# Transformer layer with differential and sparse attention and product-key experts

A Trainium2 kernel in Tile, and a series of changes to it. Each change is traced through the code, then its result is given.

The kernel streams weight and expert tiles of 128 by 2048 values through the three-slot `strm` pool. It splits each into a high and a low F32R part and multiplies both on the tensor engine into PSUM. `run_units` walks one list of such units, while generator jobs for attention, top-k, gates, expert lists and single experts are advanced by `pump` between unit steps, paced by a cost model in `clk`. Waits between jobs go through keys in `keep`, such as `("act", part, b)`, and through the unit counter `pos["k"]`. SBUF pools are opened and closed by phase, so that `ls`, `gp`, `yp` and `ex` reuse the space left by the attention and top-k pools, and recorded tile dependencies order the engines and DMAs.

## The inputs

The reference program's inputs, by name, type and shape:

~~~text
x: float32 [1, 256, 2048]
w_in: float32 [1, 2048, 5456]
w_o: float32 [1, 2048, 2048]
lambda_q1: float32 [1, 64]
lambda_k1: float32 [1, 64]
lambda_q2: float32 [1, 64]
lambda_k2: float32 [1, 64]
subln_g: float32 [1, 128]
ln1_g: float32 [1, 2048]
ln1_b: float32 [1, 2048]
peer_wq: float32 [1, 2048, 2048]
peer_k1: float32 [1, 128, 128]
peer_k2: float32 [1, 128, 128]
peer_u: float32 [1, 16384, 2048]
peer_v: float32 [1, 16384, 2048]
ln2_g: float32 [1, 2048]
ln2_b: float32 [1, 2048]
~~~

## The kernel

This version passes the check below. Parts that the changes do not touch are left out, as marked.

~~~python
from contextlib import ExitStack
import numpy as np
import concourse.bass as bass
import concourse.tile as tile
from concourse import mybir
from concourse._compat import with_exitstack
from concourse.masks import make_identity
F32 = mybir.dt.float32
F32R = mybir.dt.float32r
BF16 = mybir.dt.bfloat16
F16 = mybir.dt.float16
I32 = mybir.dt.int32
U32 = mybir.dt.uint32
AF = mybir.ActivationFunctionType
OP = mybir.AluOpType
AX = mybir.AxisListType
P = 128
S = 256
D = 2048
NK = D // P
NH = 8
NIDX = 16
ALPHA = 2.0 ** 0.25
EPS = 1e-5
NEG = -1.0e30
GONE = -3.0e38
TOPK = 64
LAM_INIT = 0.2
GSCALE = 2.0 ** 15
DIFF_SCALE = 64.0 ** -0.5
DSA_SCALE = 128.0 ** -0.5
IDX_SCALE = (64.0 ** -0.5) * (16.0 ** -0.5)
SLOPES = [float(np.float32(2.0 ** (-8.0 * k / 16.0))) for k in range(1, 17)]
SL_DIFF, SL_DSA = SLOPES[0::2], SLOPES[1::2]
RSQRT_MAGIC = float(0x5F3759DF)
STAIR = [(0, 1, 16), (1, 1, 8), (2, 1, 5), (3, 1, 4), (4, 1, 3), (5, 3, 2), (8, 8, 1)]
NCAND = 50
NEXP = 128
NGRP = 32
NOLD = 28
NS = 15
NC, LC0, LC1, LCS = 57, 48, 8, 38
ND, LD0, LD1, LDS = 24, 18, 5, 13
TAIL = 8
PADROW = P * NEXP
ASK = ([("C", q) for q in range(4)] + [("S0", q) for q in range(NS // 3)] + [("C", q) for q in range(4, 7)]
       + [("S1", q) for q in range(NS // 3)] + [("C", q) for q in range(7, -(-NC // 3))]
       + [("D", q) for q in range(-(-ND // 3))])
CUTS = [12, 27, 36, 51, 3 * (len(ASK) - -(-ND // 3)), 3 * len(ASK)]
SLACK = 6000.0
SLACK_TOPK = 2000.0
SLACK_GATE = 2500.0
SLACK_VALUES = 12000.0
POOL_SHARE = 640
GAP = 100.0
def _free(a):
    n = 1
    for d in a.shape[1:]:
        n *= d
    return n
class Paced:
    def __init__(self, eng, name, clk, done):
        self.eng, self.name, self.clk, self.done = eng, name, clk, done
    def cost(self, op, aps, kw):
        n = max(_free(a) for a in aps)
        if self.name == "PE":
            if op == "transpose":
                return 109.0
            return _free(aps[0]) / 2.2 * (4 if aps[1].dtype == F32 else 1) + 3
        if self.name == "ACT":
            return 0.833 * n + (300 if "accum_out" in kw else 210)
        if self.name == "DVE":
            if op == "match_replace":
                n += 16
            if op in ("tensor_scalar", "tensor_copy"):
                n /= 2 if any(a.dtype == F32 for a in aps if _free(a) > 1) else 4
            elif op == "tensor_tensor" and all(a.dtype == F16 for a in aps):
                n /= 2
            return (n + 66) / 0.96
        return n * (2.08 if op == "tensor_tensor" else 4.17) + 230
    def __getattr__(self, op):
        f = getattr(self.eng, op)
        if "dma" in op:
            return f
        def call(*a, **k):
# ... lines 86 to 88 left out
            if self.name != "PE" or aps[1].dtype == F32:
                for z in aps[1:]:
                    w = self.done.get((z.name, z.offset))
                    if w is None:
                        w = self.done.get(z.name, (0.0, None))
                    t = max(t, w[0] + (130.0 if w[1] == self.name else 60.0))
            t += self.cost(op, aps, k)
            c[self.name] = t
# ... lines 97 to 102 left out
def layer_kernel(ctx: ExitStack, tc: tile.TileContext, xT, x, win, wo, wq, ut, un, v, lams, sublng,
# ... lines 104 to 107 left out
    PE, ACT, DVE, POOL = (Paced(e, n, clk, done_at) for e, n in ((nc.tensor, "PE"), (nc.scalar, "ACT"),
                                                       (nc.vector, "DVE"), (nc.gpsimd, "POOL")))
    SP = nc.sync
    ctx.enter_context(tc.manual_schedule())
    const = ctx.enter_context(tc.tile_pool(name="const", bufs=1))
    strm = ctx.enter_context(tc.tile_pool(name="strm", bufs=3))
    xp = ctx.enter_context(tc.tile_pool(name="xp", bufs=1))
    pa = ctx.enter_context(tc.tile_pool(name="pa", bufs=4, space=bass.MemoryType.PSUM))
    pb = ctx.enter_context(tc.tile_pool(name="pb", bufs=4, space=bass.MemoryType.PSUM))
    dram = ctx.enter_context(tc.tile_pool(name="dram", bufs=1, space=bass.MemoryType.DRAM))
    def psA():
        return pa.tile([P, 512], F32, name="psa", tag="a")
    def psB():
        return pb.tile([P, 512], F32, name="psb", tag="b")
    def split(h, l, src):
        ACT.copy(h, src)
        DVE.tensor_tensor(l, src, h.bitcast(F32), op=OP.subtract)
    def rsqrt_newton(pool, y, xin, n, tag):
        yi = y.bitcast(I32)
        t = pool.tile([P, n], F32, name=tag + "t", tag=tag + "t")
# ... lines 128 to 135 left out
    def dma_unit():
        k = st["dma"]
        if k < len(units):
            st["dma"] = k + 1
            u = units[k]
            u["raw"] = strm.tile([P, D], F32, name="raw", tag="raw")
            if "part" in u:
                gather(u["raw"], un if u["kind"] == "C" else v, column(vidx, u["part"], u["b"]))
            else:
                SP.dma_start(u["raw"], u["src"])
    def column(index, part, b):
        c = 3 * ASK.index((part, b // 3)) + b % 3
        while keep.get("known", 0) <= c:
            pump()
        return index[:, c:c + 1]
    def gather(dst, src, index):
        nc.gpsimd.indirect_dma_start(dst, None, src, bass.IndirectOffsetOnAxis(ap=index, axis=0))
    def split_half(k, i):
# ... lines 154 to 156 left out
        if i == 0:
            u["h"] = strm.tile([P, D], F32R, name="wh", tag="wh")
            u["l"] = strm.tile([P, D], F32R, name="wl", tag="wl")
        c = slice(i * (D // 2), (i + 1) * (D // 2))
        h, l, raw = u["h"][:, c], u["l"][:, c], u["raw"][:, c]
        if u["kind"] == "S":
            while ("act", u["part"], u["b"]) not in keep:
                pump()
            a = acts[:, u["s"]:u["s"] + 1]
            ACT.activation(h, raw, AF.Copy, scale=a)
            DVE.scalar_tensor_tensor(l, raw, a, h.bitcast(F32), op0=OP.mult, op1=OP.subtract)
            return
        n = D // 2 - (POOL_SHARE if n_wo <= k < n_u else 0)
        ACT.copy(h, raw)
        DVE.tensor_tensor(l[:, :n], raw[:, :n], h[:, :n].bitcast(F32), op=OP.subtract)
        if n < D // 2:
            POOL.tensor_tensor(l[:, n:], raw[:, n:], h[:, n:].bitcast(F32), op=OP.subtract)
    def turn_quarter(k, q):
        u = units[k]
        if q == 0:
            u["h"] = strm.tile([P, D], F32R, name="wh", tag="wh")
            u["l"] = strm.tile([P, D], F32R, name="wl", tag="wl")
# ... lines 179 to 183 left out
    def split_ahead(k, s):
        if k + 1 < len(units) and units[k + 1]["kind"] == "C":
            turn_quarter(k + 1, s)
        for at, ahead, i in units[k]["at"]:
            if at == s and k + ahead < len(units) and units[k + ahead]["kind"] != "C":
                split_half(k + ahead, i)
    jobs = []
    def start(gen):
        jobs.append([0.0, gen])
    def pump(slack=None):
        for j in list(jobs):
            if slack is not None:
                if max(clk["ACT"], clk["DVE"]) > clk["PE"] + slack:
                    break
# ... lines 198 to 200 left out
            try:
                wait = next(j[1]) or 0.0
                j[0] = max(clk["step"], clk["PE"] if wait > 0 else 0.0) + wait + GAP
            except StopIteration:
                jobs.remove(j)
    later = []
    def do_later():
        for f in later:
            f()
        later.clear()
    def drain():
        do_later()
        while jobs:
            pump()
    def level():
        t = max(clk[e] for e in ("PE", "ACT", "DVE", "POOL"))
        clk.update({e: t for e in ("PE", "ACT", "DVE", "POOL")})
    pos = {"k": 0}
    AHEAD_DMA = 4
    def run_units(upto, slack=SLACK):
        while pos["k"] < upto:
            k = pos["k"]
            if k == 0:
                load_first()
                for _ in range(2):
                    dma_unit()
                for i in range(2):
                    split_half(1, i)
            if k == 2:
                load_consts()
            if k == 4:
                make_consts()
            u = units[k]
            clk["now"] = clk["PE"]
            n_late = len(later)
            for s, _ in enumerate(u["use"](u)):
                if s == 0:
                    while st["dma"] <= min(k + AHEAD_DMA - 1, len(units) - 1):
                        dma_unit()
                    if "acts" in keep:
                        load_a(k + 3)
                if s == 1 and "acts" in keep:
                    split_a(k + 1)
                split_ahead(k, s)
                for f in later[:n_late]:
                    f()
                del later[:n_late]
                pump(slack)
                clk["now"] = clk["PE"]
                n_late = len(later)
            pos["k"] = k + 1
    BOTH = ((0, 2, 0), (2, 2, 1))
    def add_unit(src, use, at=BOTH, kind="W", **more):
        units.append({"src": src, "use": use, "at": at, "kind": kind, **more})
        return len(units)
    xx = xp.tile([P, NK, 2, S], F32R, name="xx")
    xh, xl = xx[:, :, 0], xx[:, :, 1]
    ident = const.tile([P, P], F32, name="ident")
    make_identity(nc, ident)
    zero = const.tile([P, P], F32R, name="zero")
    g08 = const.tile([P, 1], F32, name="g08")
    g1T = const.tile([P, NK], F32, name="g1T")
    b1T = const.tile([P, NK], F32, name="b1T")
    kT = const.tile([P, 2, P], F32, name="kT")
    lam = const.tile([P, 1], F32, name="lam")
    zd = dram.tile([S, D], F32, name="zd")
    x1d = dram.tile([S, D], F32, name="x1d")
    gtab = dram.tile([PADROW + P, S], F32, name="gtab")
    hd = dram.tile([NOLD * P, S], F32, name="hd")
    cdr = dram.tile([P, NC, S], F32, name="cdr")
    adr = dram.tile([PADROW, S], F32, name="adr")
    mixstack = ExitStack()
    mix = mixstack.enter_context(tc.tile_pool(name="mix", bufs=1))
    mh = mix.tile([P, NK, S], F32R, name="mh")
    ml = mix.tile([P, NK, S], F32R, name="ml")
    attstack = ExitStack()
    att = attstack.enter_context(tc.tile_pool(name="att", bufs=1))
    dist = att.tile([P, 3 * P], F32, name="dist")
    cm = att.tile([P, 3 * P], F32, name="cm")
    selm = att.tile([P, 3 * P], F32, name="selm")
    isc = att.tile([P, 3 * P], F32, name="isc")
    iwn = att.tile([P, 2, NIDX], F32, name="iwn")
    ikd = att.tile([P, S], F32, name="ikd")
    skT = att.tile([P, S], F32, name="skT")
    svn = att.tile([P, 2, P], F32, name="svn")
    dvn = att.tile([P, 2, 2, 512], F32, name="dvn")
    lamt = att.tile([P, 4, 64], F32, name="lamt")
    lams2 = att.tile([P, 2], F32, name="lams2")
    def load_consts():
        SP.dma_start(lamt, bass.AP(tensor=lams.tensor, offset=lams.offset, ap=[[0, P], [64, 4], [1, 64]]))
        SP.dma_start(g08, sublng)
        SP.dma_start(g1T, ln1gT)
        SP.dma_start(b1T, ln1bT)
        SP.dma_start(kT[:, 0], k1T)
        SP.dma_start(kT[:, 1], k2T)
# ... lines 296 to 308 left out
    def load_first():
        xr = [strm.tile([P, D], F32, name="raw", tag="raw") for _ in range(2)]
        raw = strm.tile([P, D], F32, name="raw", tag="raw")
        u = units[0]
        u["raw"] = raw
        u["h"] = strm.tile([P, D], F32R, name="wh", tag="wh")
        u["l"] = strm.tile([P, D], F32R, name="wl", tag="wl")
# ... lines 316 to 348 left out
    def fold(dst, ps):
        t = const.tile([P, S], F32, name="ev", tag="ev", bufs=2)
        ACT.copy(t, ps[:, S:])
        DVE.tensor_tensor(dst, ps[:, :S], t, op=OP.add)
    def project(done):
        def use(u):
            ps = psA()
            for q in range(4):
                mm_block(u, ps, q)
                if q == 3:
                    done(ps)
                yield
        return use
# ... lines 362 to 380 left out
    def transposed_pair(dst3, src, scale=None):
        ps = psB()
        for t in range(2):
            PE.transpose(ps[:, t * P:(t + 1) * P], src[:, t * P:(t + 1) * P], ident)
        ACT.copy(dst3, ps[:, :S].rearrange("p (t c) -> p t c", t=2))
# ... lines 386 to 395 left out
    def job_index(b, iqT, ik0):
        yield
        p2 = [psB(), psB()]
        for c in range(2):
            r = slice(64 * c, 64 * c + 64)
            k = ik0 if c == 0 else ikd
            PE.matmul(p2[c][:, 0:P], iqT[r, 0:P], k[r, 0:P], start=True, stop=True)
            PE.matmul(p2[c][:, P:3 * P], iqT[r, P:S], k[r, :], start=True, stop=True)
        yield
        rl = att.tile([P, 2, 3 * P], F32, name="rl", tag="rl", bufs=2)
# ... lines 406 to 408 left out
        for c in range(2):
            hh = 2 * b + c
            for t, o in TILES:
                if hh == 0:
                    DVE.tensor_scalar(isc[:, o], rl[:, c, o], iwn[:, t, hh:hh + 1], None, op0=OP.mult)
                else:
                    DVE.scalar_tensor_tensor(isc[:, o], rl[:, c, o], iwn[:, t, hh:hh + 1], isc[:, o],
                                             op0=OP.mult, op1=OP.add)
            yield
        keep["nidx"] = keep.get("nidx", 0) + 1
    def job_select():
        while keep.get("nidx", 0) < 8:
            yield
        DVE.tensor_tensor(isc, isc, cm, op=OP.add)
        yield
        m8 = att.tile([P, 2, 8], F32, name="m8", tag="m8")
# ... lines 425 to 433 left out
    TILES = ((0, slice(0, P)), (1, slice(P, 3 * P)))
    def to_mixed(c, ps):
        ACT.copy(mh[:, c], ps)
        DVE.tensor_tensor(ml[:, c], ps, mh[:, c].bitcast(F32), op=OP.subtract)
    def wT_of(w):
        ps = psB()
        for i in range(3):
            PE.transpose(ps[:, i * P:(i + 1) * P], w[:, i * P:(i + 1) * P], ident)
        wt = att.tile([P, 3, P], F32, name="wt", tag="wt", bufs=3)
        return ps, wt
    def bias_tile(slope, m):
        b = att.tile([P, 3 * P], F32, name="bias", tag="bias", bufs=4)
        POOL.tensor_scalar(b, dist, -slope, None, op0=OP.mult)
        POOL.tensor_tensor(b, b, m, op=OP.add)
        return b
    def job_dsa(h, sqT):
# ... lines 450 to 457 left out
        lg = att.tile([P, 2, 3 * P], F32, name="lg", tag="lg", bufs=4)
        sm = att.tile([P, 8], F32, name="sm", tag="sm", bufs=4)
# ... lines 460 to 482 left out
    def job_diff(h, dqT, dkT):
# ... lines 484 to 491 left out
        lg = att.tile([P, 2, 3 * P], F32, name="lg", tag="lg", bufs=4)
        sm = att.tile([P, 16], F32, name="smd", tag="smd", bufs=4)
# ... lines 494 to 525 left out
        on = att.tile([P, 2, P], F32, name="on", tag="on", bufs=3)
# ... lines 527 to 529 left out
        rs = att.tile([P, 4], F32, name="rs", tag="rs", bufs=4)
# ... lines 531 to 543 left out
    def evac(tag, bufs, then):
        def done(ps):
            b = att.tile([P, S], F32, name=tag, tag=tag, bufs=bufs)
            fold(b, ps)
            then(b)
        return done
    keep = {}
    def got_ik(b):
        keep["ik"] = b
        start(job_ik(b))
    def got_iq(b, i):
        start(job_index(i, b, keep["ik"]))
        if i == 7:
            start(job_select())
    def got_sv(b):
        def job():
            yield
            transposed_pair(svn, b)
            yield
        start(job())
    n = 0
    def win_unit():
        nonlocal n
        n += 1
        return win[n - 1]
# ... lines 569 to 587 left out
    KORD = [8, 10, 12, 14, 0, 2, 4, 6]
# ... lines 589 to 605 left out
    def use_wo(cb, kp):
        def use(u):
            if kp == 0:
                for t in range(2):
                    for d in range(2):
                        acc[cb, t, d] = psA() if cb == 0 else psB()
            for t in range(2):
                wo_mm(u, cb, kp, t, cb == 0 and kp == 7)
                yield
                yield
        return use
    def use_wo_early(kp):
        def use(u):
# ... lines 619 to 621 left out
            if kp == 7:
# ... lines 623 to 625 left out
                for k in (6, 7):
                    wo_mm(keep["wo", k], 1, k, 1, False)
                    yield
            for _ in range(1 if kp == 7 else 3):
                yield
        return use
# ... lines 632 to 656 left out
    def ln_stats(pool, t):
        mv[t] = pool.tile([P, 2], F32, name="mv", tag=f"mv{t}")
        rstd[t] = r = pool.tile([P, 4], F32, name="rstd", tag=f"rstd{t}")
        v, y, m, w = (r[:, i:i + 1] for i in range(4))
        DVE.bn_aggr(out=mv[t], in_=bst[t])
        DVE.tensor_scalar(v, mv[t][:, 1:2], EPS, None, op0=OP.add)
        DVE.tensor_scalar(y.bitcast(I32), v.bitcast(I32), 1, None, op0=OP.logical_shift_right)
        DVE.tensor_scalar(m, v, -0.5, None, op0=OP.mult)
        DVE.tensor_scalar(y.bitcast(I32), y.bitcast(I32), -1.0, RSQRT_MAGIC, op0=OP.mult, op1=OP.add)
        for _ in range(3):
            DVE.scalar_tensor_tensor(w, y, m, y, op0=OP.mult, op1=OP.mult)
            DVE.scalar_tensor_tensor(y, w, 1.5, y, op0=OP.add, op1=OP.mult)
    def ln1_z(t, q):
        c = slice(q * 512, (q + 1) * 512)
        DVE.tensor_scalar(rt[t][:, c], rt[t][:, c], mv[t][:, 0:1], rstd[t][:, 1:2], op0=OP.subtract, op1=OP.mult)
    def ln1_x(t, q):
        ps = psA()
        x1 = ln.tile([P, 4, P], F32, name="x1q", tag="x1q", bufs=4)
# ... lines 675 to 682 left out
    def ln1_hl(t, q, x1):
        ts, c = slice(t * P, (t + 1) * P), slice(4 * q, 4 * q + 4)
        if t == 0:
            ACT.copy(xh[:, c, ts], x1)
            POOL.tensor_tensor(xl[:, c, ts], x1, xh[:, c, ts].bitcast(F32), op=OP.subtract)
            return
        DVE.tensor_copy(xh[:, c, ts], x1)
        DVE.tensor_tensor(xl[:, c, ts], x1, xh[:, c, ts].bitcast(F32), op=OP.subtract)
    for kp in range(8):
        add_unit(wo[kp], use_wo(0, kp))
    for kp in range(8):
        add_unit(wo[8 + kp], use_wo(1, kp) if kp < 4 else use_wo_early(kp),
                 ((2, 2, 0), (2, 2, 1)) if kp == 7 else BOTH)
    add_unit(wo[12], use_wo_late(4), ((0, 2, 0), (0, 2, 1)))
    add_unit(wo[13], use_wo_late(5), ((3, 2, 0), (3, 2, 1)))
    n_wo = len(units)
    def job_seg(b, qh):
        yield 3000.0 if b == 0 else 0.0
        ps = psB()
        for t in range(2):
# ... lines 703 to 718 left out
    def job_head(h):
        while keep.get(("nseg", h), 0) < 2:
            yield
        fi = tk.tile([P, 2, 2, 16], F32, name="fi", tag="fi", bufs=2)
# ... lines 723 to 734 left out
        pu = tk.tile([P, 2, 16], U32, name="pu", tag="pu", bufs=2)
        pf = tk.tile([P, 2, 16], F32, name="pf", tag="pf", bufs=2)
# ... lines 737 to 749 left out
        for t in range(2):
            oh = tk.tile([P, 16, NCAND], F32, name="oh", tag="oh", bufs=3)
# ... lines 752 to 758 left out
    def job_gate():
        while keep.get("nhead", 0) < NH:
            yield
        s = tv2.rearrange("p t h k -> p (t h) k")
        w = tk.tile([P, 2 * NH, 16], F32, name="w")
# ... lines 764 to 766 left out
        eh = tk.tile([P, 2, 2, P], I32, name="eh")
# ... lines 768 to 790 left out
    def use_wq(b):
        def done(ps):
            qh = tk.tile([P, S], F32, name="qh", tag="qh", bufs=3)
            fold(qh, ps)
            start(job_seg(b, qh))
            if b % 2:
                start(job_head(b // 2))
            if b == 15:
                start(job_gate())
        def use(u):
            level()
            for q in range(4):
                mm_split(u, keep["wq"], 1, q)
                if q == 3:
                    done(keep["wq"])
                yield
        return project(done) if b else use
    for b in range(16):
        add_unit(wq[b], use_wq(b))
    n_wq = len(units)
    def one_hots(o, i, s):
        DVE.tensor_scalar(o, iota16, iT[:, i, s:s + 1], None, op0=OP.is_equal)
    def oh_tile():
        return main.tile([P, 3, 2, P], F16, name="oh", tag="oh", bufs=4)
# ... lines 815 to 833 left out
    def job_gates(gp):
        n, ohs, ps, stg = S // 4, {}, {}, None
        rows = gtab[0:PADROW].rearrange("(i p) s -> p i s", p=P)
        while keep.get("known", 0) < CUTS[0]:
            yield
        for q in range(n + 3):
# ... lines 840 to 859 left out
            if r >= 0:
                t, k = divmod(4 * r, P)
                if k == 0:
                    stg = gp.tile([P, NEXP, P], F32, name="stg", tag="stg", bufs=1)
# ... lines 864 to 868 left out
                        ACT.dma_start(rows[:, j, t * P:(t + 1) * P], stg[:, j])
            yield -1.0e9
        keep["gates"] = True
    def job_list(ls):
        F = lambda shape, name, dt=F32: ls.tile(shape, dt, name=name)
        A = len(ASK)
        w, key = F([P, P], "lw"), F([P, P], "key")
        tmp = w
        POOL.iota(w, pattern=[[1, P]], base=0, channel_multiplier=-1, allow_small_or_imprecise_dtypes=True)
        shift, edge, less, ones = F([P, P], "shift"), F([P, P], "edge"), F([P, P], "less", F16), F([P, P], "ones", F16)
        DVE.tensor_scalar(edge, w, float(1 - P), -1.0, op0=OP.is_equal, op1=OP.mult)
        DVE.tensor_scalar(shift, w, 1.0, -1.0, op0=OP.is_equal, op1=OP.mult)
        DVE.tensor_tensor(shift, shift, ident, op=OP.add)
        DVE.tensor_scalar(less, w, 0.0, None, op0=OP.is_gt)
# ... lines 883 to 886 left out
        POOL.iota(row, pattern=[[1, P]], base=0, channel_multiplier=0, allow_small_or_imprecise_dtypes=True)
        places = F([P, 3 * P], "places", F16)
        POOL.iota(places, pattern=[[1, 3 * P]], base=0, channel_multiplier=0, allow_small_or_imprecise_dtypes=True)
        mine, first = F([P, A, 3], "mine"), F([P, A], "first")
        runs, a = [], 0
        while a < A:
            b = a + 1
            while b < A and ASK[b][0] == ASK[a][0]:
                b += 1
            runs.append((a, b, ASK[a][0]))
# ... lines 897 to 902 left out
        XX, XY = F([P, P + 9], "XX"), F([P, P + 9], "XY")
        POOL.iota(XX[:, P + 8:P + 9], pattern=[[0, 1]], base=0, channel_multiplier=1, allow_small_or_imprecise_dtypes=True)
        POOL.iota(XY[:, P + 8:P + 9], pattern=[[0, 1]], base=0, channel_multiplier=1, allow_small_or_imprecise_dtypes=True)
        yield
        while "count" not in keep:
            yield
        mk = F([P, 5, P], "mk", F16)
        DVE.tensor_tensor(mk[:, 1], some[:, 0], some[:, 1], op=OP.mult)
        for t in range(2):
            DVE.tensor_tensor(mk[:, 2 * t], some[:, t], mk[:, 1], op=OP.subtract)
            DVE.tensor_tensor(mk[:, 3 + t], mk[:, 2 * t], once[:, t], op=OP.mult)
        nn, no, n8 = F([P, 5], "nn"), F([P, 3], "no"), F([P, 8], "n8")
        DVE.tensor_reduce(nn, mk[:, :, NOLD:], axis=AX.X, op=OP.add)
        DVE.tensor_reduce(no, mk[:, 0:3, :NOLD], axis=AX.X, op=OP.add)
        new, old = slice(NOLD, P), slice(0, NOLD)
        DVE.tensor_scalar(key[:, new], mk[:, 0, new], 6.0 * P, None, op0=OP.mult)
        DVE.tensor_scalar(key[:, old], mk[:, 0, old], 3.0 * P, None, op0=OP.mult)
        for c, m, f in ((new, 1, 5), (new, 2, 4), (new, 3, 2), (new, 4, 3), (old, 1, 2), (old, 2, 1)):
            DVE.scalar_tensor_tensor(key[:, c], mk[:, m, c], float(f * P), key[:, c], op0=OP.mult, op1=OP.add)
        DVE.tensor_tensor(tmp, mk[:, 0], some[:, 1], op=OP.add)
        DVE.tensor_tensor(tmp, tmp, back, op=OP.mult)
        DVE.tensor_tensor(key, key, tmp, op=OP.add)
        yield
        srt = XX[:, 0:P]
        for r in range(P // 8):
            c = slice(8 * r, 8 * r + 8)
            DVE.max(out=srt[:, c], in_=key)
            if r < P // 8 - 1:
                DVE.match_replace(out=key, in_to_replace=srt[:, c], in_values=key, imm_value=-1.0)
            if r == 0:
                DVE.tensor_copy(n8[:, 0:2], nn[:, 3:5])
# ... lines 934 to 944 left out
                for a, b in ((2, 4), (4, 5), (3, 6), (6, 7)):
                    DVE.tensor_tensor(t8[:, b:b + 1], t8[:, a:a + 1], n8[:, a:a + 1], op=OP.add)
                c16, t16 = F([P, 8], "c16", F16), F([P, 8], "t16", F16)
                DVE.tensor_copy(c16, n8)
                DVE.tensor_copy(t16, t8)
# ... lines 950 to 953 left out
                PE.matmul(ps[:, 16:24], ones, c16, start=True, stop=True)
                tot = F([P, 24], "tot")
                ACT.copy(tot, ps[:, 0:24])
                yield
            elif r == 1:
                DVE.tensor_tensor(XX[:, P:P + 8], tot[:, 0:8], cum, op=OP.subtract)
                DVE.tensor_copy(XY[:, P:P + 4], XX[:, P:P + 4])
                for a, b in ((2, 4), (4, 5), (3, 6), (6, 7)):
                    DVE.tensor_copy(XY[:, P + b:P + b + 1], XX[:, P + a:P + a + 1])
                begin = F([P, 8, A], "begin")
                for c in range(8):
                    DVE.tensor_scalar(begin[:, c], first, tot[:, c:c + 1], None, op0=OP.add)
                ends = {"S0": tot[:, 16:17], "S1": tot[:, 17:18], "C": F([P, 1], "endc"), "D": F([P, 1], "endd")}
                DVE.tensor_tensor(ends["C"], tot[:, 13:14], tot[:, 21:22], op=OP.add)
                DVE.tensor_tensor(ends["D"], tot[:, 15:16], tot[:, 23:24], op=OP.add)
            elif r == 7:
                yield
        ACT.copy(XY[:, 0:P], srt)
        ps = psA()
        n, m = P + 2, P + 9
        PE.matmul(ps[:, 0:m], shift, XX, start=True, stop=True)
        PE.matmul(ps[:, m:2 * m], shift, XX, start=True, stop=False)
        PE.matmul(ps[:, m:2 * m], edge, XY, start=False, stop=True)
        dx = F([P, 8, n], "dx", F16)
        yield
        for h in range(2):
# ... lines 980 to 1007 left out
        for a, (part, q) in enumerate(ASK):
            cs = [c for c, at in start_of[part] if 3 * q + 2 >= at]
            sg = {}
            for c in cs:
                sg[c] = ls.tile([P, 3 * P], F16, name="sg", tag="sg", bufs=4)
# ... lines 1013 to 1022 left out
            at = ls.tile([P, 3], F32, name="at", tag="at", bufs=2)
            DVE.scalar_tensor_tensor(at, pj[:, :, P], -1.0, mine[:, a], op0=OP.mult, op1=OP.add)
            ACT.copy(i2l[:, a], pj[:, :, P + 1])
            for j in range(3):
                DVE.scalar_tensor_tensor(tmp, row, at[:, j:j + 1], pj[:, j, 0:P], op0=OP.is_equal, op1=OP.mult,
                                         accum_out=keys[:, a, j:j + 1])
            if 3 * (a + 1) in CUTS:
# ... lines 1030 to 1033 left out
        B = float(P)
# ... lines 1035 to 1043 left out
    def h_tile():
        return main.tile([P, S], F32, name="bl", tag="bl", bufs=5)
# ... lines 1046 to 1053 left out
                    def gelu():
                        ACT.activation(b, b, AF.Gelu)
                        SP.dma_start(hd[j * P:(j + 1) * P], b)
# ... lines 1057 to 1059 left out
    def halves_of(part, b):
        lo1, hi0 = (LC1, LC0) if part == "C" else (LD1, LD0)
        return [t for t, inside in enumerate((b < hi0, b >= lo1)) if inside]
    def cols_of(halves):
        return slice(halves[0] * P, (halves[-1] + 1) * P)
    def mm_half(u, ps, t, q):
        h, l, ts = u["h"], u["l"], slice(t * P, (t + 1) * P)
        o = ps[:, :S].rearrange("p (i s) -> p i s", i=2)
        for k in range(4 * q, 4 * q + 4):
            c = slice(k * P, (k + 1) * P)
            PE.matmul(o, h[:, c], xx[:, k, :, ts], start=(k == 0), stop=False)
            PE.matmul(o, l[:, c], xx[:, k, :, ts], start=False, stop=(k == NK - 1))
    def use_c(b):
        halves = halves_of("C", b)
        cols = cols_of(halves)
        def use(u):
            ps = psB()
            for q in range(4):
                if len(halves) == 2:
                    mm_block(u, ps, q)
                else:
                    mm_half(u, ps, halves[0], q)
                if q == 3:
# ... lines 1083 to 1085 left out
                    else:
                        t = const.tile([P, S], F32, name="ev", tag="ev", bufs=2)
                        ACT.copy(t[:, :P], ps[:, P:S])
                        DVE.tensor_tensor(a[:, cols], ps[:, :P], t[:, :P], op=OP.add)
                    def gelu():
                        ACT.activation(a[:, cols], a[:, cols], AF.Gelu)
                        SP.dma_start(cdr[:, b, cols], a[:, cols])
                    later.append(gelu)
                yield
        return use
    SGRP = 5
    def single_at(i):
        g, r = divmod(i, SGRP)
        return g % 2, g // 2 * SGRP + r
    def single_turn(i):
        k = single_from + 1.5 * i
        return k if k < n_c else n_c + 2.0 * (k - n_c)
    def job_singles():
        bufs, asked = {}, 0
        for i in range(2 * NS + 1):
            while pos["k"] < single_turn(i):
                yield
            if i < 2 * NS:
                t, b = single_at(i)
                if i % SGRP == 0:
                    gr = ex.tile([P, SGRP, P], F32, name="gsr", tag="gsr", bufs=1)
                    column(aidx, f"S{t}", b + SGRP - 1)
                    c = 3 * ASK.index((f"S{t}", 0)) + b
                    gi = ex.tile([P, SGRP], I32, name="gi", tag="gi", bufs=2)
                    tf = ex.tile([P, SGRP], F32, name="tf", tag="tf", bufs=2)
                    DVE.tensor_copy(tf, aidx[:, c:c + SGRP])
                    DVE.tensor_scalar(tf, tf, 2.0, float(t), op0=OP.mult, op1=OP.add)
                    DVE.tensor_copy(gi, tf)
                    for r in range(SGRP):
                        gather(gr[:, r], gtab.rearrange("e (t s) -> (e t) s", t=2), gi[:, r:r + 1])
                    yield 5000.0
                    s5 = slice(t * NS + b, t * NS + b + SGRP)
                    DVE.tensor_reduce(gate1[:, s5], gr, axis=AX.X, op=OP.add)
                    DVE.scalar_tensor_tensor(gr, gr, 0.0, row[:, None].to_broadcast([P, SGRP, P]),
                                             op0=OP.is_gt, op1=OP.mult)
                    DVE.tensor_reduce(token[:, s5], gr, axis=AX.X, op=OP.add)
                    tf = ex.tile([P, SGRP], F32, name="tf", tag="tf", bufs=2)
                    DVE.tensor_scalar(tf, token[:, s5], float(t * P), None, op0=OP.add)
                    DVE.tensor_copy(xidx[:, s5], tf)
                    yield
                s = t * NS + b
                bufs[i] = [ex.tile([P, D], F32, name="sr", tag="sr", bufs=4) for _ in range(2)]
                gather(bufs[i][0], un, column(vidx, f"S{t}", b))
                gather(bufs[i][1], x1d, xidx[:, s:s + 1])
            yield
            if i:
                t, b = single_at(i - 1)
                s = t * NS + b
                z = slice(s, s + 1)
                su, sx = bufs.pop(i - 1)
                DVE.scalar_tensor_tensor(su, su, 1.0, sx, op0=OP.mult, op1=OP.mult, accum_out=acts[:, z])
                yield
                ACT.activation(acts[:, z], acts[:, z], AF.Gelu)
                DVE.tensor_tensor(acts[:, z], acts[:, z], gate1[:, z], op=OP.mult)
                keep["act", f"S{t}", b] = True
                yield
        g2b2.extend(ex.tile([P, D], F32, name="sr", tag="sr", bufs=4) for _ in range(2))
        for z, src in zip(g2b2, (ln2g, ln2b)):
            row_bcast(z, src, 0, D)
    def load_a(k):
        while st["a"] <= min(k, n_all - 1):
            u = units[st["a"]]
            st["a"] += 1
            if u["kind"] == "S":
                continue
            u["a"] = ex.tile([P, S], F32, name="ar", tag="ar", bufs=3)
            u["g"] = ex.tile([P, S], F32, name="gr", tag="gr", bufs=3)
            cols = cols_of(u["halves"])
            if u["part"] == "C":
                SP.dma_start(u["a"][:, cols], cdr[:, u["b"], cols])
            else:
                column(vidx, u["part"], u["b"])
                c = 3 * ASK.index(("D", u["b"] // 3)) + u["b"] % 3 - CUTS[-2]
                gather(u["a"], hd, hidx[:, c:c + 1])
            gather(u["g"], gtab, column(aidx, u["part"], u["b"]))
    def split_a(k):
        if k >= n_all:
            return
        u = units[k]
        if u["kind"] == "S":
            u["ah"] = ex.tile([P, P], F32R, name="one", tag="one", bufs=3)
            DVE.tensor_scalar(u["ah"], row, token[:, u["s"]:u["s"] + 1], None, op0=OP.is_equal)
            return
        u["ah"] = ex.tile([P, S], F32R, name="ah", tag="ah", bufs=3)
        u["al"] = ex.tile([P, S], F32R, name="al", tag="al", bufs=3)
        c = cols_of(u["halves"])
        DVE.tensor_tensor(u["a"][:, c], u["a"][:, c], u["g"][:, c], op=OP.mult)
        split(u["ah"][:, c], u["al"][:, c], u["a"][:, c])
    yps = {}
    def use_v(n, single, halves):
        def use(u):
            for t in halves:
                if t not in yps:
                    yps[t] = [psA() if t == 0 else psB() for _ in range(4)]
            h, l = u["h"], u["l"]
            for c in range(4):
                vs = slice(c * 512, (c + 1) * 512)
                for t in halves:
                    ts = slice(t * P, (t + 1) * P)
                    o = (n == first_of[t], n == last_of[t])
                    if single:
                        ops = ((u["ah"], h), (u["ah"], l))
                    else:
                        ops = ((u["ah"][:, ts], h), (u["ah"][:, ts], l), (u["al"][:, ts], h))
                    for i, (a, z) in enumerate(ops):
# ... lines 1196 to 1202 left out
    def row_bcast(dst, src, c0, n=1024):
        SP.dma_start(dst, bass.AP(tensor=src.tensor, offset=src.offset + c0, ap=[[0, P], [1, n]]))
    yacc, g2b2 = {}, []
    def job_x1():
        for t in range(2):
            SP.dma_start(yacc[t], zd[t * P:(t + 1) * P])
        gb = [ex.tile([P, D], F32, name="sr", tag="sr", bufs=4) for _ in range(2)]
# ... lines 1210 to 1221 left out
    def ycols(t, db):
        return yacc[t][:, db * 512:(db + 1) * 512]
    def residual(t, db, ps):
        y = ycols(t, db)
        if db == 0:
            bst[t] = ex.tile([P, 4, 6], F32, name="bst2", tag=f"bst{t}")
        DVE.scalar_tensor_tensor(y, y, ALPHA, ps, op0=OP.mult, op1=OP.add)
        DVE.bn_stats(out=bst[t][:, db], in_=y)
    def ln2_a(t, db):
        y = ycols(t, db)
        c = slice(db * 512, (db + 1) * 512)
        DVE.scalar_tensor_tensor(y, y, mv[t][:, 0:1], g2b2[0][:, c], op0=OP.subtract, op1=OP.mult)
    def ln2_b(t, db):
        y = ycols(t, db)
        c = slice(db * 512, (db + 1) * 512)
        DVE.scalar_tensor_tensor(y, y, rstd[t][:, 1:2], g2b2[1][:, c], op0=OP.mult, op1=OP.add)
        SP.dma_start(out[t * P:(t + 1) * P, c], y)
    def ln2_start(t):
        DVE.scalar_tensor_tensor(rstd[t][:, 2:3], mv[t][:, 0:1], -1.0, rstd[t][:, 1:2], op0=OP.mult, op1=OP.mult)
    def ln2_pool(t, db):
        y = ycols(t, db)
        c = slice(db * 512, (db + 1) * 512)
        ACT.activation(y, y, AF.Identity, scale=rstd[t][:, 1:2], bias=rstd[t][:, 2:3])
        POOL.tensor_tensor(y, y, g2b2[0][:, c], op=OP.mult)
        POOL.tensor_tensor(y, y, g2b2[1][:, c], op=OP.add)
        (ACT if t else SP).dma_start(out[t * P:(t + 1) * P, c], y)
    def job_ln2():
        yield
        ln_stats(ex, 0)
        ln2_start(0)
        while not g2b2:
            yield
        for db in (2, 3):
            yield
            ln2_a(0, db)
            ln2_b(0, db)
        while st["dma"] < n_all or st["a"] < n_all:
            yield
        for db in range(2):
# ... lines 1261 to 1266 left out
    for b in range(NC):
        add_unit(None, use_c(b), kind="C", part="C", b=b)
    n_c = len(units)
    both, lone = [], []
    for part, m in (("C", NC), ("D", ND)):
        for b in range(m):
            (both if len(halves_of(part, b)) == 2 else lone).append((part, b))
    tail = [("C", b) for b in range(NC - TAIL, NC)]
    lone = [z for z in lone if z not in tail]
    single = [(f"S{t}", b) for t, b in map(single_at, range(2 * NS))]
    between = []
    while lone or single:
        if single:
            between.append(single.pop(0))
        if lone and len(single) < 1.5 * len(lone):
            between.append(lone.pop(0))
    order = []
    while both or between:
        for some_of in (both, between):
            if some_of:
                order.append(some_of.pop(0))
    order += tail
    halves = [[int(part[1])] if part[0] == "S" else halves_of(part, b) for part, b in order]
    first_of = [min(n for n, h in enumerate(halves) if t in h) for t in range(2)]
    last_of = [max(n for n, h in enumerate(halves) if t in h) for t in range(2)]
    for n, (part, b) in enumerate(order):
        one = part[0] == "S"
        add_unit(None, use_v(n, one, halves[n]), kind="S" if one else "V", part=part, b=b, halves=halves[n],
                 s=int(part[1]) * NS + b if one else 0)
    n_all = len(units)
    st["a"] = n_c
    single_from = n_all
    run_units(n_proj)
    run_units(n_proj + 6)
    drain()
    attstack.close()
    ln = mixstack.enter_context(tc.tile_pool(name="ln", bufs=1))
    for t in range(2):
        rt[t] = ln.tile([P, D], F32, name=f"rt{t}")
        SP.dma_start(rt[t], x[t * P:(t + 1) * P])
        bst[t] = ln.tile([P, 4, 6], F32, name=f"bst{t}")
    run_units(n_wo)
    for t in range(2):
        ACT.dma_start(zd[t * P:(t + 1) * P], rt[t])
    mixstack.close()
    main = ctx.enter_context(tc.tile_pool(name="main", bufs=1))
    iota16 = main.tile([P, P], F16, name="iota16")
    iT = main.tile([P, 2, S], F32, name="iT")
    gf = main.tile([P, 2, S], F32, name="gf")
    some = main.tile([P, 2, P], F16, name="some")
    once = main.tile([P, 2, P], F16, name="once")
    row = main.tile([P, P], F32, name="row")
    vidx = main.tile([P, 3 * len(ASK)], I32, name="vidx")
    aidx = main.tile([P, 3 * len(ASK)], I32, name="aidx")
    hidx = main.tile([P, CUTS[-1] - CUTS[-2]], I32, name="hidx")
    flag = main.tile([P, 1], I32, name="flag")
    acts = main.tile([P, 2 * NS], F32, name="acts")
    gate1 = main.tile([P, 2 * NS], F32, name="gate1")
    token = main.tile([P, 2 * NS], F32, name="token")
    xidx = main.tile([P, 2 * NS], I32, name="xidx")
    tkstack = ExitStack()
    tk = tkstack.enter_context(tc.tile_pool(name="tk", bufs=1))
    sx = tk.tile([P, 2, 16, P], F32, name="sx")
    tv1 = tk.tile([P, 2, 16, 16], F32, name="tv1")
    ti1 = tk.tile([P, 2, 16, 16], U32, name="ti1")
    cand = tk.tile([P, 2, NH, NCAND], F32, name="cand")
    cidx = tk.tile([P, 2, NH, NCAND], F32, name="cidx")
    tv2 = tk.tile([P, 2, NH, 16], F32, name="tv2")
    eid = tk.tile([P, 2, NH, 16], F32, name="eid")
    gs = tk.tile([P, 2 * NH], F32, name="gs")
    ei = tk.tile([P, 2, P], I32, name="ei")
    i12 = tk.tile([P, 2, 2, P], F32, name="i12")
    iota50 = tk.tile([P, NCAND], F32, name="iota50")
    gT = tk.tile([P, S], F32, name="gT")
    g16 = tk.tile([P, S], F16, name="g16")
# ... lines 1342 to 1344 left out
    SP.dma_start(gtab[PADROW:, P:S], zero.bitcast(F32))
    run_units(n_wq, SLACK_TOPK)
    while "gate" not in keep:
        run_units(pos["k"] + 1, SLACK_TOPK)
    drain()
    tkstack.close()
    ls = ctx.enter_context(tc.tile_pool(name="ls", bufs=1))
    with tc.tile_pool(name="gp", bufs=1) as gp:
        start(job_list(ls))
        start(job_count())
        start(job_gates(gp))
        while "gates" not in keep:
            run_units(pos["k"] + 1, SLACK_GATE)
    yp = ctx.enter_context(tc.tile_pool(name="yp", bufs=1))
    for t in range(2):
        yacc[t] = yp.tile([P, D], F32, name=f"yacc{t}")
    ex = ctx.enter_context(tc.tile_pool(name="ex", bufs=1))
    start(job_x1())
    run_units(pos["k"] + 3)
    while len(jobs) > 1:
        run_units(pos["k"] + 1)
    single_from = pos["k"]
    start(job_singles())
    run_units(n_c)
    keep["acts"] = True
    load_a(n_c + 2)
    split_a(n_c)
    run_units(n_all, SLACK_VALUES)
    drain()
    ln_stats(ex, 1)
    ln2_start(1)
    ln2_pool(1, 3)
    for db in (1, 2):
        ln2_a(1, db)
# ... lines 1379 to 1383 left out
    with tc.If(again > 0):
        for j in range(NEXP):
            wr = strm.tile([P, D], F32, name="raw", tag="raw")
            SP.dma_start(wr, ut[j])
            gr = ex.tile([P, S], F32, name="gr", tag="gr", bufs=3)
# ... lines 1389 to 1394 left out
            ar = ex.tile([P, S], F32, name="ar", tag="ar", bufs=3)
# ... lines 1396 to 1398 left out
        for t in range(2):
            yps[t] = [psA() if t == 0 else psB() for _ in range(4)]
        for j in range(NEXP):
            vr = strm.tile([P, D], F32, name="raw", tag="raw")
            SP.dma_start(vr, v[j * P:(j + 1) * P])
            ar = ex.tile([P, S], F32, name="ar", tag="ar", bufs=3)
# ... lines 1405 to 1425 left out
    def blocks(m):
        return m.reshape(NK, P, -1, P).transpose(2, 1, 0, 3).reshape(-1, P, D)
    def dvu(m):
        return m.reshape(4, 4, P, 512).transpose(0, 2, 1, 3).reshape(4, P, D)
# ... lines 1430 to 1448 left out
def kernel(**inputs):
# ... lines 1450 to 1453 left out
    for name, a in prepare(**inputs).items():
        a = np.ascontiguousarray(a)
        arrays[f"in_{name}_dram"] = a
        args.append(nc.dram_tensor(f"in_{name}_dram", a.shape, mybir.dt.from_np(a.dtype), kind="ExternalInput").ap())
    args.append(nc.dram_tensor("out_0_dram", (S, D), F32, kind="ExternalOutput").ap())
# ... lines 1459 to 1463 left out
~~~

## The check

Each version is built for the chip and then run in the instruction-level simulator with its race detector on. The run must end, and the outputs must be finite and agree with the reference within bounds. A version can fail by a data race (a PSUM bank conflict among them), a semaphore race, a deadlock, NaN or inf, wrong values, a read of memory that it has not written, or a refusal by the build. The simulator fills memory that was never written with NaN and refuses most reads of bytes that still belong to an earlier tile. Tile gives a tile its slot at its first write; tiles of one tag take their slots in the order in which the code first writes them, while other ready work may be reordered; a deadlock over slots is found when the kernel is built.

## Change 1, to the kernel above

This one passes the check and is taken as given; a later change starts from it.

~~~diff
--- before.py
+++ after.py
@@ -50,7 +50,6 @@
 SLACK = 6000.0
 SLACK_TOPK = 2000.0
 SLACK_GATE = 2500.0
-SLACK_VALUES = 12000.0
 POOL_SHARE = 640
 GAP = 100.0
 def _free(a):
@@ -1103,7 +1102,7 @@
     def job_singles():
         bufs, asked = {}, 0
         for i in range(2 * NS + 1):
-            while pos["k"] < single_turn(i):
+            while pos["k"] < single_from + (i * SINGLE_EVERY):
                 yield
             if i < 2 * NS:
                 t, b = single_at(i)
@@ -1249,8 +1248,6 @@
         yield
         ln_stats(ex, 0)
         ln2_start(0)
-        while not g2b2:
-            yield
         for db in (2, 3):
             yield
             ln2_a(0, db)
@@ -1295,6 +1292,7 @@
                  s=int(part[1]) * NS + b if one else 0)
     n_all = len(units)
     st["a"] = n_c
+    SINGLE_EVERY = 2.2
     single_from = n_all
     run_units(n_proj)
     run_units(n_proj + 6)
@@ -1369,7 +1367,7 @@
     keep["acts"] = True
     load_a(n_c + 2)
     split_a(n_c)
-    run_units(n_all, SLACK_VALUES)
+    run_units(n_all)
     drain()
     ln_stats(ex, 1)
     ln2_start(1)
~~~

## Change 2, on top of change 1

This one passes the check and is taken as given; some later changes start from it.

~~~diff
--- before.py
+++ after.py
@@ -1096,9 +1096,6 @@
     def single_at(i):
         g, r = divmod(i, SGRP)
         return g % 2, g // 2 * SGRP + r
-    def single_turn(i):
-        k = single_from + 1.5 * i
-        return k if k < n_c else n_c + 2.0 * (k - n_c)
     def job_singles():
         bufs, asked = {}, 0
         for i in range(2 * NS + 1):
~~~

## Change 3, to the kernel above

~~~diff
--- before.py
+++ after.py
@@ -1249,8 +1249,6 @@
         yield
         ln_stats(ex, 0)
         ln2_start(0)
-        while not g2b2:
-            yield
         for db in (2, 3):
             yield
             ln2_a(0, db)
~~~

The change removes the loop in which `job_ln2` yields until `g2b2` is non-empty, so the job goes from `ln2_start(0)` to the column blocks 2 and 3. Two things are to be checked: whether `job_singles` has extended `g2b2` by the time `ln2_a(0, 2)` indexes it, and whether the `row_bcast` writes of both `sr` tiles are issued before `ln2_a` and `ln2_b` read them.

`job_singles` extends `g2b2` after `for i in range(2 * NS + 1)`, so after i = 30. That iteration sets the `"act"` key of single 29, `("S1", 14)`, and then yields once. With 53 `both` and 50 `between` entries, and that single last in `between`, it is entry 99 of `order`. `BOTH` calls `split_half` for it at step 0 of entry 97, and `split_half` pumps until the key exists.

After its first yield `job_ln2` runs `ln_stats(ex, 0)` over `bst[0]`, which `residual` fills from sums closed at `n == last_of[t]`; `last_of[0]` is entry 102. By then `job_singles` needs at most one more resume, due after `GAP`, and it stands before `job_ln2` in `jobs`. `job_ln2` needs three resumes to reach `ln2_a(0, 2)`, so the list holds both tiles.

The extension and both `row_bcast` calls run with no yield between them, and each call names all 2048 columns of its `sr` tile. They precede `ln2_a` and `ln2_b` in program order, and the recorded tile dependency holds each vector read until the DMA has completed.

Verdict: it passes the check.

Result: the version passed the check.

## Change 4, on top of change 2

~~~diff
--- before.py
+++ after.py
@@ -50,6 +50,7 @@
 SLACK = 6000.0
 SLACK_TOPK = 2000.0
 SLACK_GATE = 2500.0
+SLACK_VALUES = 12000.0
 POOL_SHARE = 640
 GAP = 100.0
 def _free(a):
@@ -956,7 +957,6 @@
                 yield
             elif r == 1:
                 DVE.tensor_tensor(XX[:, P:P + 8], tot[:, 0:8], cum, op=OP.subtract)
-                DVE.tensor_copy(XY[:, P:P + 4], XX[:, P:P + 4])
                 for a, b in ((2, 4), (4, 5), (3, 6), (6, 7)):
                     DVE.tensor_copy(XY[:, P + b:P + b + 1], XX[:, P + a:P + a + 1])
                 begin = F([P, 8, A], "begin")
~~~

The change defines the constant `SLACK_VALUES` and removes the `DVE.tensor_copy` from `XX[:, P:P + 4]` to `XY[:, P:P + 4]` in `job_list`. Two things are to be checked: whether every column of `XY` that the matmul with `edge` reads has been written by then, and whether the schedule is independent of `SLACK_VALUES`, with `run_units(n_all)` taking its default slack.

`XY` is `F([P, P + 9], "XY")`, 137 columns. `POOL.iota` writes column 136. The loop copies into `XY[:, P + b:P + b + 1]` for b = 4, 5, 6, 7 write columns 132 to 135, and `ACT.copy(XY[:, 0:P], srt)` writes 0 to 127. The deleted copy was the printed writer of columns 128 to 131.

`PE.matmul(ps[:, m:2 * m], edge, XY, start=False, stop=True)` has m = 137 and reads all of `XY`. The two matmuls before it read `shift` and the fully written `XX`. `XY` lies in `ls`, opened after `tkstack.close()`, where `tk` kept tiles such as `sx`, so four columns still hold an earlier tile's bytes. On a chip, `edge` is -1 at partition 127, column 0, so row 0 of the product would take stale numbers in these four columns.

`SLACK_VALUES` is a module constant that no printed call passes; `run_units(n_all)` takes `slack=SLACK`, 6000.0. The schedule does not depend on it, and the fault is the read of `XY`.

Verdict: it reads memory that it has not written, or goes out of bounds.

Result: the version read memory that it had not written, or went out of bounds.

~~~text
RuntimeError: Attempt to read data for sbuf tensor XY_5570 (id: 627) accessed memory that's potentially conflicting with
  - sx_3594 (line 1324, id: 415)
~~~

## Change 5, on top of change 2

~~~diff
--- before.py
+++ after.py
@@ -905,7 +905,7 @@
         yield
         while "count" not in keep:
             yield
-        mk = F([P, 5, P], "mk", F16)
+        mk = F([P, 5, P], "mk")
         DVE.tensor_tensor(mk[:, 1], some[:, 0], some[:, 1], op=OP.mult)
         for t in range(2):
             DVE.tensor_tensor(mk[:, 2 * t], some[:, t], mk[:, 1], op=OP.subtract)
@@ -956,7 +956,6 @@
                 yield
             elif r == 1:
                 DVE.tensor_tensor(XX[:, P:P + 8], tot[:, 0:8], cum, op=OP.subtract)
-                DVE.tensor_copy(XY[:, P:P + 4], XX[:, P:P + 4])
                 for a, b in ((2, 4), (4, 5), (3, 6), (6, 7)):
                     DVE.tensor_copy(XY[:, P + b:P + b + 1], XX[:, P + a:P + a + 1])
                 begin = F([P, 8, A], "begin")
~~~

The change makes `mk` in `job_list` F32 instead of F16 and removes the `DVE.tensor_copy` that fills `XY[:, P:P + 4]` from `XX`. Two things are to be checked: whether the `ls` pool with the larger `mk` fits in SBUF beside the pools open with it, and whether every column of `XY` is written before the matmul with `edge` reads it.

`mk` holds 5 * 128 elements a partition, so F32 raises it from 1,280 to 2,560 bytes. The printed tiles of `const`, `strm`, `xp`, `main` and `ls`, with `gp` open or with `yp` and `ex` in its place, come to under 205 KiB. The Trainium skill's page "SBUF — State Buffer" leaves about 208 KiB usable. The printed tiles fit, and the wider `mk` still feeds the same reductions.

`XY` has P + 9 = 137 columns. Column 136 comes from `POOL.iota`, columns 132 to 135 from the loop over `((2, 4), (4, 5), (3, 6), (6, 7))`, and columns 0 to 127 from `ACT.copy(XY[:, 0:P], srt)`. With the copy gone, no printed line writes columns 128 to 131.

The matmul with `edge` names `XY` whole. The pool `ls` reuses space that `tkstack.close()` freed, in which `sx` took 16 KiB a partition. The read therefore meets bytes of an earlier tile, and on a chip row 0 of the product would subtract those stale values.

Verdict: it reads memory that it has not written, or goes out of bounds.

Result: the version read memory that it had not written, or went out of bounds.

~~~text
RuntimeError: Attempt to read data for sbuf tensor XY_5570 (id: 627) accessed memory that's potentially conflicting with
  - sx_3594 (line 1323, id: 415)
~~~

## Change 6, on top of change 2

~~~diff
--- before.py
+++ after.py
@@ -956,7 +956,6 @@
                 yield
             elif r == 1:
                 DVE.tensor_tensor(XX[:, P:P + 8], tot[:, 0:8], cum, op=OP.subtract)
-                DVE.tensor_copy(XY[:, P:P + 4], XX[:, P:P + 4])
                 for a, b in ((2, 4), (4, 5), (3, 6), (6, 7)):
                     DVE.tensor_copy(XY[:, P + b:P + b + 1], XX[:, P + a:P + a + 1])
                 begin = F([P, 8, A], "begin")
@@ -1245,6 +1244,8 @@
         yield
         ln_stats(ex, 0)
         ln2_start(0)
+        while not g2b2:
+            yield
         for db in (2, 3):
             yield
             ln2_a(0, db)
~~~

The change removes the `DVE.tensor_copy` from `XX[:, P:P + 4]` to `XY[:, P:P + 4]` in `job_list`, and makes `job_ln2` yield until `g2b2` is non-empty. Two things are to be checked: whether the added wait always ends, with `job_singles` able to extend `g2b2` while `job_ln2` yields, and whether all columns of `XY` are written before the matmul with `edge` reads them.

Each `yield` in the added loop returns control to `pump`, which goes on through `jobs`. `job_singles` waits on `pos["k"]`, on `column` and on its own yields, and none of these tests `job_ln2`. Its last iteration, i = 30, sets the key of `("S1", 14)`, entry 99 of `order`, for which `split_half` pumps at entry 97. The sums behind `bst[0]` close only at `last_of[0]`, entry 102. One more resume of `job_singles` extends `g2b2`, so the wait ends.

In `job_list`, `XY` has 137 columns. `ACT.copy(XY[:, 0:P], srt)` fills 0 to 127, the loop copies with b = 4 to 7 fill 132 to 135, and `POOL.iota` fills 136. The deleted line was the printed writer of 128 to 131.

`PE.matmul(ps[:, m:2 * m], edge, XY, start=False, stop=True)` reads all 137. `ls` is opened after `tkstack.close()`, so those four columns still carry bytes of `tk` tiles such as `sx`. The matmul reads them unwritten, and on a chip the -1 in `edge` would carry stale values into row 0.

Verdict: it reads memory that it has not written, or goes out of bounds.

Result: the version read memory that it had not written, or went out of bounds.

~~~text
RuntimeError: Attempt to read data for sbuf tensor XY_5570 (id: 627) accessed memory that's potentially conflicting with
  - sx_3594 (line 1325, id: 415)
~~~
